# A change to a kernel

A Trainium2 kernel in Tile. Each change is traced through the code before it is run; then its result is given, and at the end why.

## The inputs

From the reference program:

~~~python
D_MODEL = 2048
BATCH = 1
SEQ = 256
DEPTH = 2
CHUNK = 64
EPS = 1e-6
D_POOL = D_MODEL // 2
POOL_WINDOWS = (2, 4, 8, 16)
N_POOL_GROUPS = len(POOL_WINDOWS)
POOL_GROUP = D_POOL // N_POOL_GROUPS
D_CONV = D_MODEL // 2
CONV_K = 31
D_AB_IN = D_POOL + 2 * D_CONV
D_SHORT = D_MODEL
SHORT_K = 3
D_FF = 4 * D_MODEL
N_EVEN = (DEPTH + 1) // 2
N_ODD = DEPTH // 2
kernel_name = "hybrid_pool_conformer_shortconv_trunk"
_drawn_inputs = setup_inputs
def setup_inputs(seed: int = 0) -> dict:
    key = jax.random.key(seed)
    ks = jax.random.split(key, 20)
    f32 = jnp.float32
    def nrm(k, shape, scale):
        return jax.random.normal(k, shape, f32) * scale
    def gain(k, shape):
        return 1.0 + 0.02 * jax.random.normal(k, shape, f32)
    return {
        "x": jax.random.normal(ks[0], (BATCH, SEQ, D_MODEL), f32),
        "mix_pre_g": gain(ks[1], (DEPTH, D_MODEL)),
        "mix_post_g": gain(ks[2], (DEPTH, D_MODEL)),
        "ffn_pre_g": gain(ks[3], (DEPTH, D_MODEL)),
        "ffn_post_g": gain(ks[4], (DEPTH, D_MODEL)),
        "ab_w_in": nrm(ks[5], (N_EVEN, D_MODEL, D_AB_IN), D_MODEL ** -0.5),
        "pool_w": nrm(ks[6], (N_EVEN, N_POOL_GROUPS, POOL_GROUP, POOL_GROUP), POOL_GROUP ** -0.5),
        "pool_scale": 1.0 + 0.1 * jax.random.normal(ks[7], (N_EVEN, D_POOL), f32),
        "conv_w": nrm(ks[8], (N_EVEN, CONV_K, D_CONV), CONV_K ** -0.5),
        "conv_b": nrm(ks[9], (N_EVEN, D_CONV), 0.02),
        "conv_ln_g": gain(ks[10], (N_EVEN, D_CONV)),
        "conv_ln_b": nrm(ks[11], (N_EVEN, D_CONV), 0.02),
        "ab_w_out": nrm(ks[12], (N_EVEN, D_POOL + D_CONV, D_MODEL), (D_POOL + D_CONV) ** -0.5),
        "sc_w_in": nrm(ks[13], (N_ODD, D_MODEL, 3 * D_SHORT), D_MODEL ** -0.5),
        "sc_conv_w": nrm(ks[14], (N_ODD, SHORT_K, D_SHORT), SHORT_K ** -0.5),
        "sc_w_out": nrm(ks[15], (N_ODD, D_SHORT, D_MODEL), D_SHORT ** -0.5),
        "ffn_w1": nrm(ks[16], (DEPTH, D_MODEL, D_FF), D_MODEL ** -0.5),
        "ffn_w2": nrm(ks[17], (DEPTH, D_FF, D_MODEL), D_FF ** -0.5),
    }
def setup_inputs(seed=0):
    import zlib
    import numpy as np
    out = dict(_drawn_inputs(seed))
    spreads = {}
    factors = {'ffn_pre_g': 2.874,
     'ffn_post_g': 3.341,
     'conv_ln_g': 14.47,
     'conv_ln_b': 14.358,
     'mix_post_g': 2.958,
     'pool_scale': 5.002}
    for name, (base, spread) in spreads.items():
        noise = np.random.default_rng([zlib.crc32(name.encode()), seed]).standard_normal(out[name].shape)
        drawn = base * np.exp(spread * noise) if base else spread * noise
        out[name] = __import__('jax').numpy.asarray(drawn.astype(out[name].dtype))
    for name, factor in factors.items():
        out[name] = (out[name] * factor).astype(out[name].dtype)
    return out
~~~

## The kernel

This version passes the check below.

~~~python
from contextlib import ExitStack
import numpy as np
import concourse.bass as bass
import concourse.tile as tile
from concourse import mybir
from concourse.masks import make_identity
from concourse._compat import with_exitstack
F32 = mybir.dt.float32
F32R = mybir.dt.float32r
BF16 = mybir.dt.bfloat16
AF = mybir.ActivationFunctionType
ALU = mybir.AluOpType
P = 128
D = 2048
T = 256
NT = T // P
KT = D // P
CB = 512
NCB = D // CB
DFF = 4 * D
DP = D // 2
PG = DP // 4
CONV_K = 31
HALO = CONV_K - 1
WINDOWS = (2, 4, 8, 16)
EPS = 1e-6
@with_exitstack
def trunk_kernel(
    ctx: ExitStack,
    tc: tile.TileContext,
    x, mix_pre_g, mix_post_g, ffn_pre_g, ffn_post_g, ab_w_in, pool_w, pool_scale,
    conv_w, conv_b, conv_ln_g, conv_ln_b, ab_w_out, sc_w_in, sc_conv_w, sc_w_out,
    ffn_w1, ffn_w2, pool_win, inv_cnt, out,
):
    nc = tc.nc
    pe, act, dve, pool = nc.tensor, nc.scalar, nc.vector, nc.gpsimd
    cst = ctx.enter_context(tc.tile_pool(name="cst", bufs=1))
    wp = ctx.enter_context(tc.tile_pool(name="wp", bufs=9))
    xp = ctx.enter_context(tc.tile_pool(name="xp", bufs=4))
    ap_ = ctx.enter_context(tc.tile_pool(name="ap", bufs=3))
    mp = ctx.enter_context(tc.tile_pool(name="mp", bufs=2))
    tp = ctx.enter_context(tc.tile_pool(name="tp", bufs=6))
    sp = ctx.enter_context(tc.tile_pool(name="sp", bufs=8))
    ps_g = ctx.enter_context(tc.tile_pool(name="ps_g", bufs=4, space=bass.MemoryType.PSUM))
    ps_t = ctx.enter_context(tc.tile_pool(name="ps_t", bufs=2, space=bass.MemoryType.PSUM))
    ps_c = ctx.enter_context(tc.tile_pool(name="ps_c", bufs=2, space=bass.MemoryType.PSUM))
    uid = [0]
    def nm(s):
        uid[0] += 1
        return f"{s}_{uid[0]}"
    def t512(shape=(P, CB), dt=F32):
        return tp.tile(list(shape), dt, tag="t512", name=nm("t"))
    def small(n=1):
        return sp.tile([P, n], F32, tag="sm", name=nm("sm"), padded_shape=[P, 4])
    def psg():
        return ps_g.tile([P, CB], F32, tag="g", name=nm("pg"))
    def pst():
        return ps_t.tile([P, CB], F32, tag="t", name=nm("pt"))
    xs = [cst.tile([P, D], F32, tag=f"x{t}", name=f"x{t}") for t in range(NT)]
    def load_x(t, c):
        cs = slice(c * CB, (c + 1) * CB)
        nc.sync.dma_start(xs[t][:, cs], x[t * P : (t + 1) * P, cs])
    ident = cst.tile([P, P], F32, tag="ident", name="ident")
    make_identity(nc, ident)
    ones = cst.tile([P, P], F32, tag="ones", name="ones")
    pool.memset(ones, 1.0 / DP)
    eps_t = cst.tile([P, 1], F32, tag="eps", name="eps_t")
    pool.memset(eps_t, EPS)
    par = cst.tile([P, 96 + 48 + 248], F32, tag="par", name="par")
    offs = {}
    def par_load(keyed, col, eng=pool):
        rows = t512()[:, :P]
        n = 0
        for key, v in keyed:
            offs.setdefault(key, col + n)
            eng.dma_start(rows[n : n + v.shape[0], :], v)
            n += v.shape[0]
        def tr():
            p = pst()
            pe.transpose(p[:, :n], rows[:n, :], ident[:n, :n])
            act.copy(par[:, col : col + n], p[:, :n])
        return tr
    def chan_rows(src):
        return src.rearrange("l (k p) -> (l k) p", p=P)
    def pcol(key, i):
        o = offs[key] + i
        return par[:, o : o + 1]
    specs = []
    def add_seg(w, k0, nk, c0):
        ids = []
        for k in range(k0, k0 + nk, 2):
            specs.append(
                (w[k * P : (k + 2) * P, c0 : c0 + CB].rearrange("(j p) n -> p j n", p=P), 2)
            )
            ids.append(len(specs) - 1)
        return ids
    seg = {}
    w0 = ab_w_in[0]
    for key, c0 in (("v0", DP), ("g0", 2 * DP), ("v1", DP + CB), ("g1", 2 * DP + CB),
                    ("u0", 0), ("u1", CB)):
        seg[key] = add_seg(w0, 0, KT, c0)
    seg["pw"] = []
    for h in range(2):
        specs.append((pool_w[0, 2 * h : 2 * h + 2].rearrange("g (c p) e -> p (g c) e", p=P), 4))
        seg["pw"].append(len(specs) - 1)
    for h in range(2):
        for cb in range(2):
            seg.setdefault(f"o{cb}a", []).extend(add_seg(ab_w_out[0], 4 * h, 4, cb * CB))
    for cb in (2, 3):
        seg[f"o{cb}a"] = add_seg(ab_w_out[0], 0, 8, cb * CB)
    for cb in (2, 3, 0, 1):
        seg[f"o{cb}b"] = add_seg(ab_w_out[0], 8, 8, cb * CB)
    NE = 8
    def add_ffn(l):
        for e in range(NE):
            for c in range(2):
                seg[f"f1_{l}_{e}_{c}"] = add_seg(ffn_w1[l], 0, KT, (2 * e + c) * CB)
            for cb in range(NCB):
                seg[f"f2_{l}_{e}_{cb}"] = add_seg(ffn_w2[l], 8 * e, 8, cb * CB)
    add_ffn(0)
    for j in range(4):
        for key, c0 in (("C", D), ("u", 2 * D), ("B", 0)):
            seg[f"s{key}{j}"] = add_seg(sc_w_in[0], 0, KT, c0 + j * CB)
    for cb in range(NCB):
        seg[f"so{cb}"] = add_seg(sc_w_out[0], 0, KT, cb * CB)
    add_ffn(1)
    pool_lo = set()
    for key in ("f1_0_0_0", "sC0", "f1_1_0_0"):
        pool_lo |= set(range(seg[key][0], seg[key][0] + 9))
    wt = {}
    nxt = [0]
    lo_eng = [lambda i: dve]
    def prep_to(i):
        while nxt[0] <= min(i, len(specs) - 1):
            src, nj = specs[nxt[0]]
            raw = wp.tile([P, 2 * CB], F32, tag="raw", name=nm("raw"), bufs=4)
            nc.sync.dma_start(raw.rearrange("p (j n) -> p j n", j=nj), src)
            hi = wp.tile([P, 2 * CB], F32R, tag="whi", name=nm("whi"))
            lo = wp.tile([P, 2 * CB], F32R, tag="wlo", name=nm("wlo"))
            act.copy(hi, raw)
            (pool if nxt[0] in pool_lo else lo_eng[0](nxt[0])).tensor_tensor(lo, raw, hi.bitcast(F32), ALU.subtract)
            wt[nxt[0]] = (hi, lo)
            nxt[0] += 1
    AHEAD = 8
    bg = []
    def run_bg(n=7):
        while bg and n > 0:
            bg.pop(0)()
            n -= 1
    tasks = []
    def later(d, fn):
        tasks.append([d, fn])
    def tick():
        run_bg()
        for task in tasks:
            task[0] -= 1
        while True:
            due = [task for task in tasks if task[0] <= 0]
            if not due:
                break
            tasks.remove(due[0])
            due[0][1]()
    def mms(ps, lhs, ids, k0, start, stop):
        prep_to(ids[-1])
        n = 2 * len(ids)
        for i, c in enumerate(ids):
            if i and i % 2 == 0:
                tick()
            hi, lo = wt[c]
            for j in range(2):
                k = 2 * i + j
                lh, ll = lhs(k0 + k)
                wh = hi[:, j * CB : (j + 1) * CB]
                wl = lo[:, j * CB : (j + 1) * CB]
                pe.matmul(ps, lh, wh, start=start and k == 0, stop=False)
                pe.matmul(ps, lh, wl, start=False, stop=False)
                pe.matmul(ps, ll, wh, start=False, stop=stop and k == n - 1)
        tick()
    def ahead(ids, t):
        n = len(ids)
        prep_to(ids[-1] + (AHEAD // 2 if t == 0 else AHEAD))
    def split_cols(p, col0, dst, scale_cols):
        hi, lo = dst
        for j in range(4):
            pj = p[:, j * P : (j + 1) * P]
            act.activation(hi[:, col0 + j, :], pj, AF.Copy, scale=scale_cols[j])
        for j in range(4):
            pj = p[:, j * P : (j + 1) * P]
            dve.scalar_tensor_tensor(
                lo[:, col0 + j, :], pj, scale_cols[j], hi[:, col0 + j, :].bitcast(F32),
                ALU.mult, ALU.subtract,
            )
    def split_plain(src, hi, lo):
        act.copy(hi, src)
        dve.tensor_tensor(lo, src, hi.bitcast(F32), ALU.subtract)
    def transpose4(src, p):
        for j in range(4):
            pe.transpose(p[:, j * P : (j + 1) * P], src[:, j * P : (j + 1) * P], ident)
    xT = {}
    def new_xT(t):
        for h in range(2):
            xT[t, h] = (
                xp.tile([P, 8, P], F32R, tag="xh", name=nm("xh")),
                xp.tile([P, 8, P], F32R, tag="xl", name=nm("xl")),
            )
    def lhs_x(t):
        def f(k):
            hi, lo = xT[t, k // 8]
            return hi[:, k % 8, :], lo[:, k % 8, :]
        return f
    def norm_chunk(t, c, gkey, gbase):
        p = pst()
        transpose4(xs[t][:, c * CB : (c + 1) * CB], p)
        split_cols(p, 4 * (c % 2), xT[t, c // 2], [pcol(gkey, gbase + 4 * c + j) for j in range(4)])
    def sumsq(parts):
        s = small()
        dve.tensor_reduce(s, parts, mybir.AxisListType.X, ALU.add)
        return s
    def row_ssq(t):
        parts = small(4)
        for c in range(4):
            junk = tp.tile([P, CB], BF16, tag="junk", name=nm("junk"), bufs=2)
            act.activation(junk, xs[t][:, c * CB : (c + 1) * CB], AF.Square,
                           accum_out=parts[:, c : c + 1])
        v = small()
        dve.tensor_scalar(v, sumsq(parts), 1.0 / D, EPS, ALU.mult, ALU.add)
        return v
    def rsqrt(v, y=None, root=None):
        s = small()
        if root:
            root(s)
        else:
            act.activation(s, v, AF.Sqrt)
        y = y or small()
        dve.reciprocal(y, s)
        h = small()
        dve.scalar_tensor_tensor(h, y, v, y, ALU.mult, ALU.mult)
        dve.tensor_scalar(h, h, -0.5, 1.5, ALU.mult, ALU.add)
        dve.tensor_tensor(y, y, h, ALU.mult)
        return y
    ms, rr, nparts = {}, {}, {}
    def row_scale(t):
        rr[t] = sp.tile([P, 1], F32, tag="rr", name=nm("rr"), bufs=4)
        rsqrt(row_ssq(t), rr[t])
    def post_gain(src, l, cb):
        g = mp.tile([P, CB], F32, tag="gp", name=nm("gp"))
        nc.sync.dma_start(g, src[l, cb * CB : (cb + 1) * CB].partition_broadcast(P))
        return g
    def close_row(t, s, nxt_gain, final=False):
        if not final:
            new_xT(t)
        for c in range(4):
            cs = slice(c * CB, (c + 1) * CB)
            if final and c == 0:
                for q in (slice(0, CB // 2), slice(CB // 2, CB)):
                    dve.scalar_tensor_tensor(xs[t][:, q], ms[t][:, q], s, xs[t][:, q],
                                             ALU.mult, ALU.add)
                    nc.sync.dma_start(out[t * P : (t + 1) * P, q], xs[t][:, q])
                continue
            dve.scalar_tensor_tensor(xs[t][:, cs], ms[t][:, cs], s, xs[t][:, cs], ALU.mult, ALU.add)
            if final:
                nc.sync.dma_start(out[t * P : (t + 1) * P, cs], xs[t][:, cs])
            else:
                later(2 + (c + 1) // 2, lambda c=c: norm_chunk(t, c, *nxt_gain))
    for t in range(NT):
        new_xT(t)
    first = par_load((("mix_pre", chan_rows(mix_pre_g)),), 0, act)
    ps_v = [psg(), psg()]
    def first_mm(t, i):
        lhs = lhs_x(t)
        hi, lo = wt[seg["v0"][i]]
        for k in (2 * i, 2 * i + 1):
            lh, ll = lhs(k)
            sl = slice((k % 2) * CB, (k % 2 + 1) * CB)
            pe.matmul(ps_v[t], lh, hi[:, sl], start=k == 0, stop=False)
            pe.matmul(ps_v[t], lh, lo[:, sl], start=False, stop=False)
            pe.matmul(ps_v[t], ll, hi[:, sl], start=False, stop=k == KT - 1)
    def first_norm(t, c):
        norm_chunk(t, c, "mix_pre", 0)
    first()
    for c in range(NCB):
        load_x(0, c)
        if c == 0:
            prep_to(0)
        load_x(1, c)
        first_norm(0, c)
        first_norm(1, c)
        for i in (2 * c, 2 * c + 1):
            prep_to(i)
            for t in range(NT):
                first_mm(t, i)
    rest = [
        par_load((("ffn_pre", chan_rows(ffn_pre_g)), ("conv_b", chan_rows(conv_b)),
                  ("ln_g", chan_rows(conv_ln_g)), ("ln_b", chan_rows(conv_ln_b)),
                  ("pool_scale", chan_rows(pool_scale))), 32),
        par_load((("scw", chan_rows(sc_conv_w[0])),), 96),
        par_load((("cw", chan_rows(conv_w[0])[:124]),), 144),
        par_load((("cw2", chan_rows(conv_w[0])[124:]),), 268),
    ]
    for t in range(NT):
        row_scale(t)
    for i, tr in enumerate(rest):
        later(1 + i, tr)
    pp = mp.tile([P, 8, HALO + T], F32, tag="m", name="pp")
    pool.memset(pp[:, :, :HALO], 0.0)
    cs_ = mp.tile([P, 8, T], F32, tag="m", name="cs_")
    def conv_half(h):
        accs = [ps_c.tile([P, 2, T], F32, tag="c", name=nm("acc")) for _ in range(2)]
        for k in range(CONV_K):
            for i in range(4):
                def op(k=k, i=i):
                    ct = 4 * h + i
                    a = accs[i // 2][:, i % 2, :]
                    src = pp[:, ct, k : k + T]
                    wcol = pcol("cw", k * 8 + ct)
                    if k == 0:
                        dve.tensor_scalar(a, src, wcol, pcol("conv_b", ct), ALU.mult, ALU.add)
                    else:
                        dve.scalar_tensor_tensor(a, src, wcol, a, ALU.mult, ALU.add)
                bg.append(op)
        for i in range(2):
            bg.append(lambda i=i: act.copy(cs_[:, 4 * h + 2 * i : 4 * h + 2 * i + 2, :], accs[i]))
    def gate_t(h, t, gl):
        p = pst()
        transpose4(gl, p)
        act.copy(
            pp[:, 4 * h : 4 * h + 4, HALO + t * P : HALO + (t + 1) * P],
            p.rearrange("p (c n) -> p c n", c=4),
        )
        if t == NT - 1:
            conv_half(h)
    uh, ul = {}, {}
    yT = {}
    pd_, pwin, icnt = {}, [], {}
    def load_pool():
        for s in range(2):
            raw = wp.tile([P, 2 * CB], F32, tag="raw", name=nm("rw"), bufs=4)
            nc.sync.dma_start(raw, pool_win[:, s * 1024 : (s + 1) * 1024])
            w = ap_.tile([P, 2 * CB], F32R, tag="ah" if s == 0 else "al", name=nm("pwin"))
            act.copy(w, raw)
            pwin.append(w)
    def pool_sum(g):
        ic = t512((P, T))
        nc.sync.dma_start(ic, inv_cnt[g * T : (g + 1) * T].partition_broadcast(P))
        p = pst()
        for c in range(2):
            ct = 2 * g + c
            o = p[:, c * T : (c + 1) * T]
            n = 0
            for s in range(2):
                for m in (uh[s], ul[s]):
                    pe.matmul(o, m[:, ct * P : (ct + 1) * P], pwin[s][:, g * T : (g + 1) * T],
                              start=n == 0, stop=n == 3)
                    n += 1
        pd = t512((P, 2, T))
        dve.tensor_tensor(
            pd, p.rearrange("p (c n) -> p c n", c=2),
            ic.unsqueeze(1).to_broadcast([P, 2, T]), ALU.mult,
        )
        ph = tp.tile([P, 2, T], F32R, tag="ph", name=nm("ph"), bufs=2)
        pl = tp.tile([P, 2, T], F32R, tag="pl", name=nm("pl"), bufs=2)
        split_plain(pd, ph, pl)
        pd_[g] = (ph, pl)
    def new_yT(i):
        yT[i] = (
            xp.tile([P, 4, T], F32R, tag="xh", name=nm("yh")),
            xp.tile([P, 4, T], F32R, tag="xl", name=nm("yl")),
        )
    def pool_mix(g):
        ph, pl = pd_[g]
        wh, wl = wt[seg["pw"][g // 2]]
        if g % 2 == 0:
            new_yT(g // 2)
        yh, yl = yT[g // 2]
        q = pst()
        for e in range(2):
            o = q[:, e * T : (e + 1) * T]
            n = 0
            for c in range(2):
                base = ((g % 2) * 2 + c) * 256 + e * P
                sh, sl_ = wh[:, base : base + P], wl[:, base : base + P]
                for a, b in ((sh, ph), (sl_, ph), (sh, pl)):
                    pe.matmul(o, a, b[:, c, :], start=n == 0, stop=n == 5)
                    n += 1
            kt = 2 * g + e
            sc = pcol("pool_scale", kt)
            act.activation(yh[:, kt % 4, :], o, AF.Copy, scale=sc)
            dve.scalar_tensor_tensor(yl[:, kt % 4, :], o, sc, yh[:, kt % 4, :].bitcast(F32),
                                     ALU.mult, ALU.subtract)
    vps = {}
    for t in range(NT):
        vps[t] = ps_v[t]
    for key in ("g0", "v1", "g1", "u0", "u1"):
        h = int(key[1])
        ids = seg[key]
        if key == "g0":
            lo_eng[0] = lambda i: pool
        if key == "u0":
            load_pool()
        for t in range(NT):
            ahead(ids, t)
            ps = psg()
            mms(ps, lhs_x(t), ids, 0, True, True)
            if key[0] == "v":
                vps[t] = ps
            elif key[0] == "g":
                sg = t512()
                act.activation(sg, ps, AF.Sigmoid, scale=rr[t])
                gl = t512()
                dve.scalar_tensor_tensor(gl, vps[t], rr[t], sg, ALU.mult, ALU.mult)
                later(1, lambda h=h, t=t, gl=gl: gate_t(h, t, gl))
            else:
                if h == 0:
                    uh[t] = ap_.tile([P, DP], F32R, tag="ah", name=nm("uh"))
                    ul[t] = ap_.tile([P, DP], F32R, tag="al", name=nm("ul"))
                sl = slice(h * CB, (h + 1) * CB)
                act.activation(uh[t][:, sl], ps, AF.Copy, scale=rr[t])
                dve.scalar_tensor_tensor(
                    ul[t][:, sl], ps, rr[t], uh[t][:, sl].bitcast(F32), ALU.mult, ALU.subtract
                )
        if key[0] == "u":
            prep_to(seg["pw"][-1])
            for i in range(2):
                later(1 + i, lambda g=2 * h + i: pool_sum(g))
                later(3 + i, lambda g=2 * h + i: pool_mix(g))
    def lhs_y(t):
        def f(k):
            hi, lo = yT[k // 4]
            return hi[:, k % 4, t * P : (t + 1) * P], lo[:, k % 4, t * P : (t + 1) * P]
        return f
    def ln_stats(t):
        xc = cs_[:, :, t * P : (t + 1) * P]
        mean = pst()[:, :P]
        for ct in range(8):
            pe.matmul(mean, ones, xc[:, ct, :], start=ct == 0, stop=ct == 7)
        dve.tensor_tensor(xc, xc, mean.unsqueeze(1).to_broadcast([P, 8, P]), ALU.subtract)
        sqs = []
        for h in range(2):
            sq = t512((P, 4, P))
            act.activation(sq, xc[:, 4 * h : 4 * h + 4, :], AF.Square)
            sqs.append(sq)
        later(1, lambda: ln_apply(t, xc, sqs))
    def ln_apply(t, xc, sqs):
        tsl = slice(t * P, (t + 1) * P)
        var = pst()[:, :P]
        for ct in range(8):
            pe.matmul(var, ones, sqs[ct // 4][:, ct % 4, :], start=ct == 0, stop=ct == 7)
        v = t512((P, P))
        dve.tensor_scalar(v, var, EPS, None, ALU.add)
        s = t512((P, P))
        act.activation(s, v, AF.Sqrt)
        y = t512((P, P))
        dve.reciprocal(y, s)
        dve.tensor_tensor(v, v, y, ALU.mult)
        dve.tensor_tensor(v, v, y, ALU.mult)
        dve.tensor_scalar(v, v, -0.5, 1.5, ALU.mult, ALU.add)
        dve.tensor_tensor(y, y, v, ALU.mult)
        dve.tensor_tensor(xc, xc, y.unsqueeze(1).to_broadcast([P, 8, P]), ALU.mult)
        for h in range(2):
            z = t512((P, 4, P))
            for i in range(4):
                ct = 4 * h + i
                dve.tensor_scalar(z[:, i, :], xc[:, ct, :], pcol("ln_g", ct), pcol("ln_b", ct),
                                  ALU.mult, ALU.add)
            sg = t512((P, 4, P))
            act.activation(sg, z, AF.Sigmoid)
            if t == NT - 1 and h == 1:
                warm = small()
                act.activation(warm, sg[:, 0, 0:1], AF.Sqrt)
            dve.tensor_tensor(z, z, sg, ALU.mult)
            hi, lo = yT[2 + h]
            split_plain(z, hi[:, :, tsl], lo[:, :, tsl])
    def mix_evac(t, cb, ps, gp, parts):
        junk = tp.tile([P, CB], BF16, tag="junk", name=nm("junk"), bufs=2)
        i = nparts[t] = nparts.get(t, -1) + 1
        act.activation(junk, ps, AF.Square, accum_out=parts[t][:, i % 4 : i % 4 + 1])
        dve.tensor_tensor(ms[t][:, cb * CB : (cb + 1) * CB], ps, gp, ALU.mult)
    def mix_close(t, parts, nxt_gain, final=False):
        base = small()
        dve.tensor_scalar(base, sumsq(parts[t][:, :3]), 1.0 / D, EPS, ALU.mult, ALU.add)
        last = parts[t][:, 3:4]
        v = small()
        dve.scalar_tensor_tensor(v, last, 1.0 / D, base, ALU.mult, ALU.add)
        r = rsqrt(v, root=lambda s: act.activation(s, last, AF.Sqrt, bias=base, scale=1.0 / D))
        close_row(t, r, nxt_gain, final)
    pss = {}
    for h in range(2):
        for cb in range(2):
            ids = seg[f"o{cb}a"][2 * h : 2 * h + 2]
            for t in range(NT):
                prep_to(ids[-1] + 4)
                if h == 0:
                    pss[cb, t] = psg()
                mms(pss[cb, t], lhs_y(t), ids, 4 * h, h == 0, h == 1)
    part = {}
    for t in range(NT):
        part[t] = ap_.tile([P, 2 * CB], F32, tag="ah", name=nm("opart"))
        for cb in range(2):
            act.copy(part[t][:, cb * CB : (cb + 1) * CB], pss[cb, t])
    for cb in (2, 3):
        ids = seg[f"o{cb}a"]
        for t in range(NT):
            prep_to(ids[-1] + 4)
            pss[cb, t] = psg()
            if (cb, t) == (2, 0):
                run_bg(10**6)
                for h in range(2):
                    new_yT(2 + h)
                for i in range(NT):
                    later(1 + i, lambda i=i: ln_stats(i))
            mms(pss[cb, t], lhs_y(t), ids, 0, True, False)
    parts = {t: sp.tile([P, 4], F32, tag="pt", name=nm("parts"), bufs=4) for t in range(NT)}
    lo_eng[0] = lambda i: dve
    for t in range(NT):
        ms[t] = mp.tile([P, D], F32, tag="m", name=nm("m"))
    gps = {}
    for cb, t in ((2, 0), (2, 1), (3, 0), (3, 1), (0, 0), (1, 0), (0, 1), (1, 1)):
        ids = seg[f"o{cb}b"]
        if cb not in gps:
            gps[cb] = post_gain(mix_post_g, 0, cb)
        ahead(ids, t)
        if cb >= 2:
            ps = pss[cb, t]
            mms(ps, lhs_y(t), ids, 8, False, True)
        else:
            ps = psg()
            mms(ps, lhs_y(t), ids, 8, True, True)
            o = part[t][:, cb * CB : (cb + 1) * CB]
            dve.tensor_tensor(o, ps, o, ALU.add)
            ps = o
        mix_evac(t, cb, ps, gps[cb], parts)
        if cb == 1:
            mix_close(t, parts, ("ffn_pre", 0))
    def ffn(l, nxt_gain, final=False):
        for t in range(NT):
            later(3 + t, lambda t=t: row_scale(t))
        parts = {t: sp.tile([P, 4], F32, tag="pt", name=nm("parts"), bufs=4) for t in range(NT)}
        for t in range(NT):
            ms[t] = mp.tile([P, D], F32, tag="m", name=nm("m"))
        for e in range(NE):
            aT = {t: (ap_.tile([P, 8, P], F32R, tag="ah", name=nm("ah")),
                      ap_.tile([P, 8, P], F32R, tag="al", name=nm("al"))) for t in range(NT)}
            for c in range(2):
                ids = seg[f"f1_{l}_{e}_{c}"]
                for t in range(NT):
                    ahead(ids, t)
                    ps = psg()
                    mms(ps, lhs_x(t), ids, 0, True, True)
                    rl = t512()
                    act.activation(rl, ps, AF.Relu, scale=rr[t])
                    a = t512()
                    act.activation(a, rl, AF.Square)
                    def tr(a=a, dst=aT[t], sl=slice(4 * c, 4 * c + 4)):
                        p = pst()
                        transpose4(a, p)
                        split_plain(p.rearrange("p (c n) -> p c n", c=4),
                                    dst[0][:, sl, :], dst[1][:, sl, :])
                    later(1, tr)
            def lhs_a(t):
                hi, lo = aT[t]
                return lambda k: (hi[:, k, :], lo[:, k, :])
            last = e == NE - 1
            order = [(cb, t) for cb in range(NCB) for t in range(NT)]
            if last:
                order = [(0, 0), (1, 0), (0, 1), (1, 1), (2, 0), (3, 0), (2, 1), (3, 1)]
            gps = {}
            for cb, t in order:
                ids = seg[f"f2_{l}_{e}_{cb}"]
                ahead(ids, t)
                ps = psg()
                mms(ps, lhs_a(t), ids, 0, True, True)
                dst = ms[t][:, cb * CB : (cb + 1) * CB]
                if e == 0:
                    act.copy(dst, ps)
                    continue
                dve.tensor_tensor(dst, ps, dst, ALU.add)
                if last:
                    if cb not in gps:
                        gps[cb] = post_gain(ffn_post_g, l, cb)
                    junk = tp.tile([P, CB], BF16, tag="junk", name=nm("junk"), bufs=2)
                    act.activation(junk, dst, AF.Square, accum_out=parts[t][:, cb : cb + 1])
                    eng = pool if final and (cb, t) == (NCB - 1, NT - 1) else dve
                    eng.tensor_tensor(dst, dst, gps[cb], ALU.mult)
                    if cb == NCB - 1:
                        mix_close(t, parts, nxt_gain, final)
    ffn(0, ("mix_pre", KT))
    for t in range(NT):
        later(3 + t, lambda t=t: row_scale(t))
    def sc_pad(j, t, pr, pad, cv):
        p = pst()
        transpose4(pr, p)
        act.copy(pad[:, :, 2 + t * P : 2 + (t + 1) * P], p.rearrange("p (c n) -> p c n", c=4))
        if t < NT - 1:
            return
        for k in range(3):
            for i in range(4):
                wcol = pcol("scw", k * 16 + 4 * j + i)
                if k == 0:
                    dve.tensor_scalar(cv[:, i, :], pad[:, i, :T], wcol, None, ALU.mult)
                else:
                    dve.scalar_tensor_tensor(cv[:, i, :], pad[:, i, k : k + T], wcol,
                                             cv[:, i, :], ALU.mult, ALU.add)
    def sc_gate(j, t, bs, cv):
        p = pst()
        transpose4(bs, p)
        tsl = slice(t * P, (t + 1) * P)
        yv = t512((P, 4, P))
        dve.tensor_tensor(yv, p.rearrange("p (c n) -> p c n", c=4), cv[:, :, tsl], ALU.mult)
        split_plain(yv, yT[j][0][:, :, tsl], yT[j][1][:, :, tsl])
    for j in range(4):
        cg = {}
        pj = mp.tile([P, 2, 4, 2 + T], F32, tag="m", name=nm("pj"))
        pad, cv = pj[:, 0], pj[:, 1, :, :T]
        pool.memset(pad[:, :, :2], 0.0)
        yT[j] = (
            (ap_ if j < 3 else xp).tile([P, 4, T], F32R, tag="ah" if j < 3 else "xh", name=nm("yh")),
            (ap_ if j < 3 else xp).tile([P, 4, T], F32R, tag="al" if j < 3 else "xl", name=nm("yl")),
        )
        for key in ("C", "u", "B"):
            ids = seg[f"s{key}{j}"]
            for t in range(NT):
                ahead(ids, t)
                ps = psg()
                mms(ps, lhs_x(t), ids, 0, True, True)
                if key == "C":
                    cg[t] = t512()
                    act.activation(cg[t], ps, AF.Copy, scale=rr[t])
                elif key == "u":
                    pr = t512()
                    dve.scalar_tensor_tensor(pr, ps, rr[t], cg[t], ALU.mult, ALU.mult)
                    later(1, lambda j=j, t=t, pr=pr, pad=pad, cv=cv: sc_pad(j, t, pr, pad, cv))
                else:
                    bs = t512()
                    act.activation(bs, ps, AF.Copy, scale=rr[t])
                    later(1, lambda j=j, t=t, bs=bs, cv=cv: sc_gate(j, t, bs, cv))
    parts = {t: sp.tile([P, 4], F32, tag="pt", name=nm("parts"), bufs=4) for t in range(NT)}
    for t in range(NT):
        ms[t] = mp.tile([P, D], F32, tag="m", name=nm("m"))
    for cb in range(NCB):
        ids = seg[f"so{cb}"]
        gp = post_gain(mix_post_g, 1, cb)
        for t in range(NT):
            ahead(ids, t)
            ps = psg()
            mms(ps, lhs_y(t), ids, 0, True, True)
            mix_evac(t, cb, ps, gp, parts)
            if cb == NCB - 1:
                mix_close(t, parts, ("ffn_pre", KT))
    ffn(1, None, final=True)
def _constants():
    win = np.zeros((P, 2, 4, T), np.float32)
    inv = np.zeros((4, T), np.float32)
    for g, w in enumerate(WINDOWS):
        for t in range(T):
            cnt = min(t + 1, w)
            inv[g, t] = np.float32(1.0) / np.float32(cnt)
            for s in range(t - cnt + 1, t + 1):
                win[s % P, s // P, g, t] += 1.0
            win[t % P, t // P, g, t] -= cnt
    return win.reshape(P, -1), inv.reshape(-1)
_INS = ["x", "mix_pre_g", "mix_post_g", "ffn_pre_g", "ffn_post_g", "ab_w_in", "pool_w",
        "pool_scale", "conv_w", "conv_b", "conv_ln_g", "conv_ln_b", "ab_w_out", "sc_w_in",
        "sc_conv_w", "sc_w_out", "ffn_w1", "ffn_w2"]
def kernel(**inputs):
    import concourse.bacc as _bacc
    from concourse.bass_utils import run_bass_kernel_spmd as _run
    nc = _bacc.Bacc("TRN2", target_bir_lowering=False, num_devices=1)
    arrays, args = {}, []
    for name in _INS:
        a = np.ascontiguousarray(inputs[name])
        if name == "x":
            a = a.reshape(T, D)
        arrays[f"in_{name}_dram"] = a
        args.append(nc.dram_tensor(f"in_{name}_dram", a.shape, mybir.dt.from_np(a.dtype),
                                   kind="ExternalInput").ap())
    for name, a in zip(("pool_win", "inv_cnt"), _constants()):
        arrays[f"in_{name}_dram"] = a
        args.append(nc.dram_tensor(f"in_{name}_dram", a.shape, mybir.dt.from_np(a.dtype),
                                   kind="ExternalInput").ap())
    args.append(nc.dram_tensor("out_0_dram", (T, D), F32, kind="ExternalOutput").ap())
    with tile.TileContext(nc, schedule_with_timeline_sim=True) as tc:
        trunk_kernel(tc, *args)
    r = _run(nc, [arrays], core_ids=[0])
    return r.results[0]["out_0_dram"].reshape(1, T, D)
~~~

## The check

Each version is built for the chip and then run in the instruction-level simulator with its race detector on. The run must end, and the outputs must be finite and agree with the reference within bounds. A version can fail by a data race, a semaphore race, a deadlock, NaN or inf, wrong values, a read of memory that it has not written, or a refusal by the build. The simulator fills memory that was never written with NaN and refuses most reads of bytes that still belong to an earlier tile. Tile gives a tile its slot at its first write; tiles of one tag take their slots in the order in which the code first writes them, while other ready work may be reordered; a deadlock over slots is found when the kernel is built.

## Change 1, to the kernel above

~~~diff
--- before.py
+++ after.py
@@ -124,10 +124,12 @@
     for cb in range(NCB):
         seg[f"so{cb}"] = add_seg(sc_w_out[0], 0, KT, cb * CB)
     add_ffn(1)
-    pool_lo = set()
+    pool_lo, lazy_lo = set(), set()
     for key in ("f1_0_0_0", "sC0", "f1_1_0_0"):
-        pool_lo |= set(range(seg[key][0], seg[key][0] + 9))
+        lazy_lo |= set(seg[key])
+        pool_lo |= set(seg[key][1::2])
     wt = {}
+    pending = {}
     nxt = [0]
     lo_eng = [lambda i: dve]
     def prep_to(i):
@@ -138,8 +140,16 @@
             hi = wp.tile([P, 2 * CB], F32R, tag="whi", name=nm("whi"))
             lo = wp.tile([P, 2 * CB], F32R, tag="wlo", name=nm("wlo"))
             act.copy(hi, raw)
-            (pool if nxt[0] in pool_lo else lo_eng[0](nxt[0])).tensor_tensor(lo, raw, hi.bitcast(F32), ALU.subtract)
-            wt[nxt[0]] = (hi, lo)
+            i_, on_pool = nxt[0], nxt[0] in pool_lo
+            def low(raw=raw, hi=hi, lo=lo, on_pool=on_pool, eng=lo_eng[0](i_)):
+                for s in ((slice(0, CB), slice(CB, 2 * CB)) if on_pool else (slice(None),)):
+                    (pool if on_pool else eng).tensor_tensor(
+                        lo[:, s], raw[:, s], hi.bitcast(F32)[:, s], ALU.subtract)
+            if i_ in lazy_lo and not on_pool:
+                pending[i_] = low
+            else:
+                low()
+            wt[i_] = (hi, lo)
             nxt[0] += 1
     AHEAD = 8
     bg = []
@@ -175,6 +185,29 @@
                 pe.matmul(ps, lh, wh, start=start and k == 0, stop=False)
                 pe.matmul(ps, lh, wl, start=False, stop=False)
                 pe.matmul(ps, ll, wh, start=False, stop=stop and k == n - 1)
+        tick()
+    def mms_wide(ps, lhs, ids):
+        n = 2 * len(ids)
+        prep_to(ids[-1])
+        for i, c in enumerate(ids):
+            if i == n // 4:
+                tick()
+            for j in range(2):
+                k = 2 * i + j
+                wh = wt[c][0][:, j * CB : (j + 1) * CB]
+                lh, ll = lhs(k)
+                pe.matmul(ps, lh, wh, start=k == 0, stop=False)
+                pe.matmul(ps, ll, wh, start=False, stop=False)
+        tick()
+        for i, c in enumerate(ids):
+            if i == n // 4:
+                tick()
+            if c in pending:
+                pending.pop(c)()
+            for j in range(2):
+                k = 2 * i + j
+                pe.matmul(ps, lhs(k)[0], wt[c][1][:, j * CB : (j + 1) * CB],
+                          start=False, stop=k == n - 1)
         tick()
     def ahead(ids, t):
         n = len(ids)
@@ -234,9 +267,9 @@
         y = y or small()
         dve.reciprocal(y, s)
         h = small()
-        dve.scalar_tensor_tensor(h, y, v, y, ALU.mult, ALU.mult)
+        dve.tensor_scalar(h, y, v, y, ALU.mult, ALU.mult)
         dve.tensor_scalar(h, h, -0.5, 1.5, ALU.mult, ALU.add)
-        dve.tensor_tensor(y, y, h, ALU.mult)
+        dve.tensor_scalar(y, y, h, None, ALU.mult)
         return y
     ms, rr, nparts = {}, {}, {}
     def row_scale(t):
@@ -480,7 +513,7 @@
         dve.tensor_scalar(base, sumsq(parts[t][:, :3]), 1.0 / D, EPS, ALU.mult, ALU.add)
         last = parts[t][:, 3:4]
         v = small()
-        dve.scalar_tensor_tensor(v, last, 1.0 / D, base, ALU.mult, ALU.add)
+        dve.tensor_scalar(v, last, 1.0 / D, base, ALU.mult, ALU.add)
         r = rsqrt(v, root=lambda s: act.activation(s, last, AF.Sqrt, bias=base, scale=1.0 / D))
         close_row(t, r, nxt_gain, final)
     pss = {}
@@ -545,7 +578,10 @@
                 for t in range(NT):
                     ahead(ids, t)
                     ps = psg()
-                    mms(ps, lhs_x(t), ids, 0, True, True)
+                    if (e, c, t) == (0, 0, 0):
+                        mms_wide(ps, lhs_x(t), ids)
+                    else:
+                        mms(ps, lhs_x(t), ids, 0, True, True)
                     rl = t512()
                     act.activation(rl, ps, AF.Relu, scale=rr[t])
                     a = t512()
@@ -573,14 +609,13 @@
                 if e == 0:
                     act.copy(dst, ps)
                     continue
-                dve.tensor_tensor(dst, ps, dst, ALU.add)
+                dve.tensor_tensor(ps if last else dst, ps, dst, ALU.add)
                 if last:
                     if cb not in gps:
                         gps[cb] = post_gain(ffn_post_g, l, cb)
                     junk = tp.tile([P, CB], BF16, tag="junk", name=nm("junk"), bufs=2)
-                    act.activation(junk, dst, AF.Square, accum_out=parts[t][:, cb : cb + 1])
-                    eng = pool if final and (cb, t) == (NCB - 1, NT - 1) else dve
-                    eng.tensor_tensor(dst, dst, gps[cb], ALU.mult)
+                    act.activation(junk, ps, AF.Square, accum_out=parts[t][:, cb : cb + 1])
+                    dve.tensor_tensor(dst, ps, gps[cb], ALU.mult)
                     if cb == NCB - 1:
                         mix_close(t, parts, nxt_gain, final)
     ffn(0, ("mix_pre", KT))
@@ -621,7 +656,10 @@
             for t in range(NT):
                 ahead(ids, t)
                 ps = psg()
-                mms(ps, lhs_x(t), ids, 0, True, True)
+                if (j, key, t) == (0, "C", 0):
+                    mms_wide(ps, lhs_x(t), ids)
+                else:
+                    mms(ps, lhs_x(t), ids, 0, True, True)
                 if key == "C":
                     cg[t] = t512()
                     act.activation(cg[t], ps, AF.Copy, scale=rr[t])
~~~

### Trace

1. The diff, hunk by hunk.
 - `pool_lo`, `lazy_lo`, `pending`: for each of the segments `f1_0_0_0`, `sC0`, `f1_1_0_0`, `lazy_lo` takes all ids and `pool_lo` takes `seg[key][1::2]`. Previously `pool_lo` was a run of nine.
 - `prep_to`: the write of `lo` becomes the closure `low`. It runs at once, in two halves on pool or whole on the other engine, or it goes into `pending`. Tags `raw` (4 bufs), `whi` (9), `wlo` (9).
 - `mms_wide`: a new routine with two passes over one PSUM bank; the second pops `pending`.
 - `rsqrt` and `mix_close`: four vector instructions become `tensor_scalar` with [P,1] scalars, on tag `sm`.
 - `ffn`: the first tile of e=0, c=0 calls `mms_wide`.
 - last e of `ffn`: the sum goes into `ps`, the square reads `ps`, and the gain multiply is always on dve.
 - short conv: j=0, "C", t=0 calls `mms_wide`.

2. Which ids are deferred. `add_seg(ffn_w1[0], 0, KT, ...)` steps k by 2 over 16, so a segment has 8 ids. Call those of `f1_0_0_0` a0 to a7. `seg[key][1::2]` is a1, a3, a5, a7, which go to pool at once. The test `if i_ in lazy_lo and not on_pool` puts a0, a2, a4, a6 into `pending`. Is each popped before its first use? `f1_0_0_0` is used first at (e, c, t) = (0, 0, 0), which is `mms_wide`; `pending.pop(c)()` stands before the matmuls that read `wt[c][1]`. At t=1 `mms` reads the same tiles, by then written in code order. The other two segments are likewise met first through `mms_wide`. No unwritten `lo` is read in code order.

3. When those ids are prepared. The specs run o2b, o3b, o0b, o1b, then `f1_0_0_0`. Each o-b segment has 4 ids. The last trip of the loop, (1, 1), calls `ahead(ids, 1)`, which is `prep_to(ids[-1] + 8)`; that reaches a7. So all eight have their load and `hi` emitted, and a1, a3, a5, a7 have `lo` emitted, before ffn begins. Then `ahead(ids, 0)` in `ffn` prepares up to `ids[-1] + 4`, the first four ids of `f1_0_0_1`; call them b0 to b3. These are not in `lazy_lo`, so their `low()` runs at once. Only then does `mms_wide` start, and its first pop comes in its second pass.

4. The order of first writes for `wlo` in the code is therefore: a1, a3, a5, a7, b0, b1, b2, b3, then a0, a2, a4, a6. Tiles of one tag are first written in the order in which the code writes them, so the `lo` of a0 takes its slot after the `lo` of a7 and after b3.

5. Do four `raw` slots suffice? A `raw` is released only after its last reader. For a1 that is the pool subtract; for a0 it is the deferred `low`, which captured `raw=raw`. By hand, once earlier raws are free:
 - a0, a1, a2, a3 are loaded: four slots used.
 - pool finishes a1: its slot goes to a4.
 - pool finishes a3: its slot goes to a5.
 - pool finishes a5: its slot goes to a6.
 - held now: a0, a2, a4, a6. All four wait for deferred subtracts.
 - the load `nc.sync.dma_start(raw.rearrange(...), src)` for a7 has no slot.

 A slot comes free only when one of the deferred subtracts runs. The first of these writes the `lo` of a0. By step 4 that write follows the first write of the `lo` of a7, which reads the raw of a7, which has no slot. The chain closes on itself: raw a7 → low a0 → lo a7 → raw a7.

6. Could reordering escape it? Other ready work may move, but the first writes within tag `wlo` may not, and the deferred subtract is such a first write. Its engine (dve) does not matter, and a free `wlo` slot does not help either. The cycle does not depend on timing.

7. Is there a second cycle, with `raw` set aside? `wlo` has 9 slots. By the order of step 4, a1, a3, a5, a7, b0, b1, b2, b3 and a0 fill nine. The `lo` of a2 needs a release. The a tiles are read again by t=1 of the segment, after the wide call; the b tiles later still. The matmuls of t=0's second pass, and of t=1, need a2's `lo`. Nothing is released, so this is a second cycle.

 `whi` gives a third: a0 to a7 and b0 fill nine. The `hi` of b1 needs the `hi` of a0 released, which t=1's matmuls do. Those follow the `lo` of a0, which by step 4 follows the `lo` of b1, which reads the `hi` of b1. In the earlier form the `lo` writes ran in id order, so a0's pair could be consumed without b1 existing.

8. The wide accumulation itself. `start=k == 0` sits only on the first matmul of pass one, `stop=k == n - 1` only on the last of pass two. With n = 16, `i == n // 4` is i = 4, so one tick falls in each pass besides the two between and after. Other PSUM tiles made by ticks are separate tiles of whole banks, so the zero region, which the Trainium skill gives as the whole 2 KiB bank over the written quadrants, is not shared. Sums are the same three products, and `ll` with `wl` stays absent as before.

9. The half writes on pool: `lo[:, s]` and `raw[:, s]` cover columns 0 to 511 and 512 to 1023, all of `lo`. All are SBUF operands. This is fine.

10. The small vector changes. `dve.tensor_scalar(h, y, v, y, ALU.mult, ALU.mult)` computes y·v·y, with two [P,1] pointer scalars of the same dtype F32. The Trainium skill's vector page requires only that two such scalars share a dtype. `dve.tensor_scalar(v, last, 1.0 / D, base, ...)` gives last/D + base, the same value. `tensor_scalar(y, y, h, None, ALU.mult)` is y·h.

11. The last-e change. `dve.tensor_tensor(ps if last else dst, ps, dst, ALU.add)` has one PSUM input and one SBUF input, with an F32 PSUM output, so the limit of one PSUM tensor input holds. Act then reads `ps`, and dve reads `ps` and `gps`; the tile framework orders accesses to one bank by two engines. The gain multiply no longer runs on pool, which could not read PSUM, so the engine choice is legal. `ms[t]` is then written with the gained sum, as before.

12. Weighing. The values, operands and PSUM use check out. The slot order does not: four deferred subtracts pin all four `raw` buffers, while the first of them must come after a subtract that needs a fifth. This cycle is met at the first lazy segment, holds on every schedule, and is reinforced by the `wlo` and `whi` cycles of step 7. The forecast is that scheduling stops with a deadlock over slots when the kernel is built, before any value is computed.

Verdict before the run: it deadlocks (chance of passing: 4 in 100).

### Result

The version deadlocked.

~~~text
DeadlockException: Deadlock detected!
Tile gp_1461_7671 (needed by I-7672, InstDMACopy from kernel.py::280) is waiting for a slot of tag 'gp' of pool 'mp' (bufs=2); all of that tag's slots are held by gp_1427_7503, gp_1442_7558.
Tile raw_444_2430 (needed by I-2431, InstDMACopy from kernel.py::139) is waiting for a slot of tag 'raw' of pool 'wp' (bufs=4); all of that tag's slots are held by raw_408_2296, raw_414_2308, raw_435_2413, raw_441_2425.
If the tiles on a line above must be live at the same time, raise bufs= for their tag or give some of them another tag.
  line 719, in kernel: with tile.TileContext(nc, schedule_with_timeline_sim=True) as tc:
~~~

## Trying a fix

Step 5 found this: raw_408, raw_414, raw_435 and raw_441 are a0, a2, a4 and a6, and raw_444 is a7. Deferring one fewer leaves a fourth slot moving. Step 7's `wlo` and `whi` cycles also need b0 to b3 kept behind the deferred writes.

~~~diff
--- before.py
+++ after.py
@@ -127,5 +127,5 @@
     pool_lo, lazy_lo = set(), set()
     for key in ("f1_0_0_0", "sC0", "f1_1_0_0"):
-        lazy_lo |= set(seg[key])
+        lazy_lo |= set(seg[key][:6])
         pool_lo |= set(seg[key][1::2])
     wt = {}
@@ -212,5 +212,5 @@
     def ahead(ids, t):
         n = len(ids)
-        prep_to(ids[-1] + (AHEAD // 2 if t == 0 else AHEAD))
+        prep_to(ids[-1] + (0 if ids[0] in pending else AHEAD // 2 if t == 0 else AHEAD))
     def split_cols(p, col0, dst, scale_cols):
         hi, lo = dst
~~~

Only a0, a2 and a4 pin `raw`, so a5, a6 and a7 pass through the fourth slot. The `wlo` order becomes a1, a3, a5, a6, a7, a0, a2, a4, eight tiles against nine, and b0 follows once `pending` is empty. All three lazy segments have this shape. No buffer grows. The remaining risk is a fault in the scalar or PSUM changes that the deadlock hid; the trace found none, so passing is likely. Chance of passing: 86 in 100.

The patched version passed the check.

The pass confirms that three deferred ids get past four `raw` slots; the patched version was not run on a chip. The patch cures the fault. It gives up deferring id 6 and preparing b0 to b3 before the wide call. The `wlo` cycle of step 7, which the fix cites, is not shown for the failing version; with the first hunk alone, though, a1, a3, a5, a6, a7 and b0 to b3 would fill the nine `wlo` slots before the `lo` of a0. No run tested either hunk alone. A fifth `raw` slot, if room allows, would spare id 6.

## Why change 1 failed

The deciding rule is the stated one that tiles of one tag are first written in code order. A `raw` slot is freed only by its last reader, and here that reader is also the first write of a `wlo` tile, so deferring it moves its place in that order. Before the change every subtract was emitted beside its load, in id order, so each `raw` could be read without a later one. The build stops during ordering, so no program exists. The message's `gp` line names later gain tiles that `post_gain` loads, whose readers are behind the stalled work; the patch leaves `gp` alone, and it passed.

The trace in hindsight. The forecast was right, and step 5 decided it.

Step 1, "four vector instructions become `tensor_scalar`": false; two in `rsqrt` and one in `mix_close` make three. Nor are all their scalars on tag `sm`: `row_scale` passes `rsqrt` a `y` of tag `rr`.

Step 7, "The matmuls of t=0's second pass, and of t=1, need a2's `lo`": false for ids 0 and 1. The t=1 matmuls on a0 need only a0's `lo` and fill another PSUM tile, so they may run and free its slot; that `wlo` cycle is not shown. Step 12 repeats it. The `whi` cycle of step 7 does recount by the code (nine slots: a0 to a7 and b0), but no run showed it; the patched version lacks it, since b0 to b3 are prepared after the deferred writes.

To carry over. When a change defers the last reader of a rotating buffer while later ids keep loading, count the slots those pending readers hold, and check whether the deferred write's place in its own tag's first-write order comes after a write that still needs such a slot.
